# A change to a kernel

A Trainium2 kernel in raw Bass. Each change is traced through the code before it is run; then its result is given, and at the end why.

## The inputs

From the reference program:

~~~python
D_MODEL = 1024
BATCH = 1
SEQ = 512
DEPTH = 2
DEC_BATCH = 8
DEC_SEQ = 4
PAST_LEN = 4096
PAGE_SIZE = 128
D_FF = 2816
ML_HEADS = 4
ML_DK = 128
ML_DV = D_MODEL // ML_HEADS
GLA_HEADS = 4
GLA_DK = 128
GLA_DV = D_MODEL // GLA_HEADS
GLA_RANK = 16
GLA_TAU = 16.0
LRU_WIDTH = D_MODEL
LRU_BLOCKS = 8
LRU_BW = LRU_WIDTH // LRU_BLOCKS
LRU_C = 8.0
CONV_W = 4
CHUNK = 64
N_BRANCH = 3
EPS = 1e-6
ML_QK = ML_HEADS * ML_DK
GLA_QK = GLA_HEADS * GLA_DK
SPLITS = (ML_QK, ML_QK, D_MODEL, D_MODEL, 2 * ML_HEADS, GLA_QK, GLA_QK, D_MODEL, D_MODEL, GLA_RANK, LRU_WIDTH, LRU_WIDTH, N_BRANCH * D_MODEL)
D_IN = ML_QK * 2 + D_MODEL * 2 + 2 * ML_HEADS + GLA_QK * 2 + D_MODEL * 2 + GLA_RANK + LRU_WIDTH * 2 + N_BRANCH * D_MODEL
kernel_name = 'hybrid_mlstm_gla_rglru_macaron_step'
F32 = jnp.float32
~~~

The reference program's inputs, by name, type and shape:

~~~text
x_prompt: float32 [1, 512, 1024]
x_sample: float32 [8, 4, 1024]
state_mlstm_C: float32 [2, 8, 4, 256, 128]
state_mlstm_n: float32 [2, 8, 4, 128]
state_mlstm_m: float32 [2, 8, 4]
state_gla_S: float32 [2, 8, 4, 128, 256]
state_lru_h: float32 [2, 8, 1024]
state_lru_conv: float32 [2, 8, 3, 1024]
norm_ffn1: float32 [2, 1024]
w_ffn1_in: float32 [2, 1024, 5632]
w_ffn1_out: float32 [2, 2816, 1024]
norm_mix: float32 [2, 1024]
w_in: float32 [2, 1024, 11288]
b_ml_if: float32 [2, 8]
g_ml_norm: float32 [2, 1024]
w_gla_lr2: float32 [2, 16, 512]
b_gla_gate: float32 [2, 512]
g_gla_norm: float32 [2, 1024]
w_conv: float32 [2, 4, 1024]
b_conv: float32 [2, 1024]
w_lru_a: float32 [2, 8, 128, 128]
b_lru_a: float32 [2, 1024]
w_lru_i: float32 [2, 8, 128, 128]
b_lru_i: float32 [2, 1024]
lru_lambda: float32 [2, 1024]
w_out: float32 [2, 1024, 1024]
norm_ffn2: float32 [2, 1024]
w_ffn2_in: float32 [2, 1024, 5632]
w_ffn2_out: float32 [2, 2816, 1024]
norm_final: float32 [1024]
~~~

## The kernel

This version passes the check below. Parts that the changes do not touch are left out, as marked.

~~~python
from contextlib import ExitStack
import concourse.bass as bass
from concourse import mybir
F32 = mybir.dt.float32
F32R = mybir.dt.float32r
I32 = mybir.dt.int32
ALU = mybir.AluOpType
ACT = mybir.ActivationFunctionType
ds = bass.ds
P = 128
D = 1024
KT = D // P
DEPTH = 2
T = 512
SEQS, TS = 8, 4
NS = SEQS * TS
N = T + NS
HALF = N // 2
FF = 2816
HEADS = 4
DK = 128
DV = D // HEADS
C = 128
NC = T // C
EPS = 1e-6
NEG = -1e30
LEVELS = [64, 32, 16, 8, 4, 2, 1]
NL = len(LEVELS)
NLS = 2
# ... lines 30 to 43 left out
LAYER_BLOCKS = BLK_FFN2 + FFN_BLOCKS
# ... lines 45 to 47 left out
LAYER_TILES = TILE_FFN2 + FFN_TILES
V_MIX, V_FFN2, V_NEXT, V_GML, V_GGLA = 0, 8, 16, 24, 32
V_CONV, V_BCONV, V_BA, V_BI, V_LAM, V_BGLA = 40, 72, 80, 88, 96, 104
# ... lines 51 to 55 left out
def spread(ap, dim, n):
    shape = list(ap.shape)
    shape[dim] = n
    return ap.broadcast_to(shape)
class Chain:
    def __init__(self, eng, sem, ready):
        self.eng, self.sem, self.ready, self.n = eng, sem, ready, 0
        self.spare = eng.alloc_register(f"{sem.name}_spare")
        eng.reg_mov(self.spare, 1)
    def hold(self):
        self.eng.reg_alu(self.spare, self.spare, 1, ALU.max)
# ... lines 67 to 72 left out
    def link(self, ins):
        self.n += 1
        ins.then_inc(self.sem, 1)
        self.eng.wait_ge(self.sem, self.n)
CONST_LOADS = 10
def trunk(nc, x_T, w_up1, w_down1, w_mix, w_gates, w_o, w_up2, w_down2, vec, b_if, w_lr2, w_ra, w_ri, consts, level_masks,
          m0, c0, n0, s0, h0, conv0, o_y, o_pc, o_pm, o_ps, o_ph, o_pconv,
          o_sc, o_sn, o_sm, o_ss, o_sh, o_sconv, rows_dram):
    with ExitStack() as ctx:
        def sb(name, shape, dt=F32, where=ctx):
            return where.enter_context(nc.sbuf_tensor(name, shape, dt))
        def sem(name):
            return ctx.enter_context(nc.semaphore(name))
# ... lines 86 to 92 left out
        V = sb("vectors", [P, V_ALL])
        ones = sb("ones", [P, P])
        ident = sb("ident", [P, P])
        eps_t = sb("eps_t", [P, 1])
# ... lines 97 to 114 left out
        t8 = sb("t8", [P, SEQS])
# ... lines 116 to 125 left out
        heads = ExitStack()
# ... lines 127 to 129 left out
        heads = ExitStack()
        qT = sb("qT", [P, N], where=heads)
        kT = sb("kT", [P, N], where=heads)
        qs = sb("qs", [P, N], where=heads)
        val = sb("val", [P, NC + 1, DV + P], where=heads)
        seven = sb("seven", [P, NL, N], where=heads)
        wS = sb("wS", [P, N], where=heads)
        Kw = sb("Kw", [P, NC, P], where=heads)
        Kts = sb("Kts", [NS, P], where=heads)
        Kws = sb("Kws", [NS, SEQS, P], where=heads)
# ... lines 140 to 146 stand in the diff
        cols = sb("cols", [P, 8], where=heads)
        lr2 = sb("lr2", [P, P], where=heads)
        heads.close()
        lru = ExitStack()
        mh = sb("mh", [P, KT, N], F32R, lru)
# ... lines 152 to 158 stand in the diff
        tt = sb("tt", [P, N], where=lru)
        hseq = sb("hseq", [P, 2, N], where=lru)
# ... lines 161 to 173 left out
        Q = psum("mix", [P, 4, 512])
# ... lines 175 to 179 left out
        tile_free = sem("tile_free")
# ... lines 181 to 190 left out
        gate_in = sem("gate_in")
# ... lines 192 to 198 stand in the diff
        init_done = sem("init_done")
        a_rows = sem("a_rows_loaded")
# ... lines 201 to 215 stand in the diff
        l_act = sem("l_act")
# ... lines 217 to 220 left out
        RB, SI, EM, Ex = seven[:, 0:4, :], seven[:, 4, :], seven[:, 5, :], seven[:, 6, :]
        glr = xg[64:80, :]
        kh, bc, eb = sq, acc, sd
        def halves(ap):
            return ap.rearrange("p (a b) -> p a b", a=2)
        def banks(p):
            return p[:, :, 0:HALF]
# ... lines 228 to 313 left out
        def _(pe):
# ... lines 315 to 368 left out
            def value_tiles(t, j):
                for which, starts in enumerate(([c * C for c in range(NC)], [N - C])):
                    pe.wait_ge(tile_free, t + which + 1)
# ... lines 372 to 378 left out
                    mm.then_inc(tile_done, 1)
            def pair_block(n, t, j, after_first=None):
                block_ready(n)
                tile(t, 0, KT, 2 * P, 0, weights=(wh[:, j], wl[:, j]))
                if after_first:
                    after_first()
                tile(t + 1, 1, KT, 2 * P, P, weights=(wh[:, j], wl[:, j]))
            def gate_block(L):
# ... lines 387 to 391 left out
                for c in range(NC + 1):
                    tok = c * C if c < NC else N - C
                    mm = pe.matmul(Q[:, 2, c:c + 1], acc[:, tok:tok + C], ones[:, 0:1], start=True, stop=True)
                mm.then_inc(norm_sum, 1)
            def sample_states(b_, v, out_col, lhs_of):
                for s_ in range(SEQS):
                    mm = pe.matmul(Q[:, b_, out_col + s_ * TS:out_col + (s_ + 1) * TS], lhs_of(s_, v),
# ... lines 399 to 407 stand in the diff
                for h in range(2):
                    mm = pe.matmul(Q[:, b_ + h, 0:HALF], ones[:], src[:, h * HALF:(h + 1) * HALF], start=True, stop=True)
                mm.then_inc(done, 1)
            def mlstm_head(L, i):
# ... lines 412 to 414 left out
                pair_block(n, t, 0)
                block_ready(n + 1)
# ... lines 417 to 423 stand in the diff
                for c in range(NC):
                    sl = slice(c * C, (c + 1) * C)
                    pe.transpose(Q[:, 1, sl], kT[:, sl], ident[:])
                sm = slice(T, N)
                pe.matmul(Q[0:NS, 2, 0:NS], kT[:, sm], qT[:, sm], start=True, stop=True)
                pe.transpose(Q[0:NS, 2, NS:NS + P], kT[:, sm], ident[:])
                for c in range(NC + 1):
                    m = C if c < NC else NS
# ... lines 432 to 478 stand in the diff
                mm.then_inc(b_z, 1)
# ... lines 480 to 524 stand in the diff
                        for c in range(NC):
                            sl = slice(c * C, (c + 1) * C)
                            pe.matmul(Q[:, v, sl], val[:, c, vs], wS[:, sl], start=True, stop=c == 0)
                            if c:
                                pe.matmul(Q[:, v, sl], Cst[:, c - 1, vs], qs[:, sl], start=False, stop=True)
                    pe.wait_ge(b_cs, B * 16 + 16)
                    for v in range(2):
                        pe.matmul(Q[:, 2, v * NS:(v + 1) * NS], val[0:NS, NC, v * P:(v + 1) * P], wS[0:NS, sm],
# ... lines 533 to 556 stand in the diff
                pair_block(n, t, s0_)
                gates(0)
# ... lines 559 to 584 left out
        def _(act):
# ... lines 586 to 596 left out
            def ln_1p_exp_neg_abs(dst, src, done):
                chain.link(act.activation(dst, src, ACT.Abs))
                chain.link(act.activation(dst, dst, ACT.Exp, scale=-1.0))
                act.activation(dst, dst, ACT.Ln, bias=one_t[0:dst.shape[0], :]).then_inc(done, 1)
# ... lines 601 to 604 left out
            for m in range(KT):
                if m:
                    act.wait_ge(acc_ready, m)
                act.activation(sq[:], x[:, m, :], ACT.Square).then_inc(sq_ready, 1)
            def norm_root(k, tokens_too=False):
# ... lines 610 to 612 left out
                act.activation(halves(sd[:]), banks(Q[:, 0:2]), ACT.Sqrt, bias=eps_t[:],
                               scale=1.0 / D).then_inc(sd_ready, 1)
            def tile_taken(t):
                act.wait_ge(tile_free, t + 3)
            def squares(t, m):
                tile_taken(t)
                act.activation(sq[:], x[:, m, :], ACT.Square).then_inc(sq_ready, 1)
# ... lines 620 to 633 left out
            def gate_tiles(t):
# ... lines 635 to 652 stand in the diff
                act.wait_ge(a_rows, B * 16 + 16)
                act.activation(SI, RB[:, 1, :], ACT.Exp)
                act.activation(EM, RB[:, 2, :], ACT.Exp).then_inc(a_si, 1)
                act.wait_ge(state_stored, stored)
                act.dma_start(CS[:], c0[L, i]).then_inc(a_cs, 16)
                act.dma_start(nS[:, 0, :], n0[L, i]).then_inc(a_cs, 16)
                act.wait_ge(a_exin, B + 1)
                for c in range(NC):
                    sl = slice(c * C, (c + 1) * C)
                    act.activation(Ex[:, sl], Ex[:, sl], ACT.Exp, bias=cols[:, c:c + 1])
                act.activation(Ex[0:NS, T:N], Ex[0:NS, T:N], ACT.Exp, bias=cols[0:NS, NC:NC + 1]).then_inc(a_ex, 1)
                gates = gate_tiles(t + 4)
# ... lines 665 to 686 stand in the diff
                act.wait_ge(b_diff, B + 1)
                inv = 1.0 / 16.0
                act.activation(seven[:, 0:NL - NLS, 0:T], seven[:, 0:NL - NLS, 0:T], ACT.Exp, scale=inv)
                act.activation(seven[:, NL - NLS:NL, :], seven[:, NL - NLS:NL, :], ACT.Exp, scale=inv)
                act.activation(eb[:], bc[:], ACT.Exp, scale=inv)
# ... lines 692 to 706 stand in the diff
                def gates(j):
# ... lines 708 to 711 left out
                    act.activation(halves(ii[:]), banks(Q[:, 2:4]), ACT.Sigmoid,
                                   bias=V[:, ds(g + V_BI, 1)]).then_inc(l_sig, 1)
# ... lines 714 to 716 left out
                    act.activation(tt[:], rr[:], ACT.Tanh, scale=nc8[:, ds(c, 1)]).then_inc(l_at, 1)
                    act.wait_ge(l_min, k + 1)
                    act.activation(tt[:], tt[:], ACT.Sqrt).then_inc(l_mult, 1)
# ... lines 720 to 729 left out
            with act.Fori(0, DEPTH) as L:
# ... lines 731 to 737 left out
                act.dma_start(o_pm[L], m_out[:, 0:1]).then_inc(state_stored, 16)
# ... lines 739 to 747 stand in the diff
                with act.Fori(0, KT // 4) as i:
                    act.dma_start(wra[:], w_ra[L, i]).then_inc(l_w, 16)
                    act.dma_start(wri[:], w_ri[L, i]).then_inc(l_w, 16)
# ... lines 751 to 762 left out
        def _(dve):
# ... lines 764 to 767 left out
            def tile_ready(t):
                dve.wait_ge(tile_done, t + 3)
            def take(t, slot, dst, scale=None):
# ... lines 771 to 775 left out
                ins.then_inc(tile_free, 1)
                dve.wait_ge(tile_free, t + 3)
            def prepare(m, g_col, n_sq):
# ... lines 779 to 782 left out
                tt_(acc[:], acc[:], sq[:], ALU.add).then_inc(acc_ready, 1)
                dve.wait_ge(acc_ready, n_sq + 1)
            def residual(t, slot, m, scale):
                tile_ready(t)
                stt(halves(x[:, m, :]), banks(pair[slot]), scale, halves(x[:, m, :]),
                    ALU.mult, ALU.add).then_inc(tile_free, 1)
# ... lines 789 to 825 left out
            for l in range(DEPTH):
                s_ = slice(l * KT, (l + 1) * KT)
                lam = V[:, l * V_COLS + V_LAM:l * V_COLS + V_LAM + KT]
                link(ts_(t8[:, 0:KT], lam, -1.0, 0.0, ALU.mult, ALU.max))
                link(tt_(t8[:, 0:KT], t8[:, 0:KT], c8[:, s_], ALU.add))
                link(ts_(c8[:, s_], t8[:, 0:KT], -8.0, None, ALU.mult))
# ... lines 832 to 839 stand in the diff
            dve.wait_ge(lru_done, 1)
# ... lines 841 to 844 left out
            def gate_rows(L):
# ... lines 846 to 850 left out
                tt_(halves(glr), g[64:80], rs2[64:80], ALU.mult).then_inc(tile_free, GATE_TILES)
                link(ts_(R[4], R[4], bif[:, ds(L, 1), 0], None, ALU.add))
                ts_(R[5], R[5], bif[:, ds(L, 1), 1], None, ALU.add).then_inc(gate_in, 1)
# ... lines 854 to 870 left out
                sv = [r[:, T:N].rearrange("p (s t) -> p s t", t=TS) for r in R]
                link(tt_(sv[1], sv[0], spread(m0_.unsqueeze(2), 2, TS), ALU.add))
# ... lines 873 to 885 stand in the diff
                if kind == "silu":
                    link(tt_(Gm[:, v, :], Gm[:, v, :], tg[:], ALU.mult))
                if kind == "branch":
                    link(stt(Gm[:, v, :], Gm[:, v, :], V[:, ds(g_col, 1)], tg[:], ALU.mult, ALU.mult))
            def states(c_, width, dec, b_of, up, done, base):
                dve.wait_ge(up, base + (c_ + 1))
                src = Q[:, b_of(c_), 0:width]
                if c_ == 0:
                    ins = dve.tensor_copy(Cst[:, 0, 0:width], src)
                else:
# ... lines 896 to 922 stand in the diff
                chain.restart()
                take(t, 0, qT[:])
# ... lines 925 to 928 left out
                link(tt_(Ex[:, 0:T].rearrange("p (c t) -> p c t", c=NC),
# ... lines 930 to 937 stand in the diff
                dve.wait_ge(a_ex, B + 1)
# ... lines 939 to 941 left out
                link(tt_(Kw[:], Q[:, 1, :].rearrange("p (c t) -> p c t", c=NC),
                         spread(exv[:, :, C - 1:C], 2, P), ALU.mult))
# ... lines 944 to 982 stand in the diff
                chain.restart()
                dve.wait_ge(b_z, B + 1)
                z, l_, la = seven[:, 0, :], seven[:, 1, :], seven[:, 2, :]
                ts_(halves(z), banks(Q[:, 0:2]), V[:, ds(L * V_COLS + i + V_BGLA, 1)], None,
                    ALU.add).then_inc(b_zin, 1)
# ... lines 988 to 990 left out
                for l in range(NL):
# ... lines 992 to 997 left out
                    ins = tt_(ev[:, :, 0, :], mid, bv[:, :, 0, :], ALU.subtract)
# ... lines 999 to 1004 left out
                take(t, 0, qT[:], DK ** -0.5)
# ... lines 1006 to 1011 stand in the diff
                    for a, src in ((1, qT), (0, kT)):
                        sv = src[:, 0:m_].rearrange("p (n a h) -> p n a h", a=2, h=h_)
# ... lines 1014 to 1023 stand in the diff
                    ring(r)
                    av = wS[:, 0:T].rearrange("p (c t) -> p c t", c=NC)
                    src = Q[:, r % 4, :].rearrange("p (c t) -> p c t", c=NC)
                    if r == 0:
                        ins = tt_(av, src, spread(ident[:].unsqueeze(1), 1, NC), ALU.mult)
                    else:
                        chain.hold()
# ... lines 1031 to 1042 stand in the diff
                As = wS[0:NS, T:N]
                link(tt_(As, Q[0:NS, 1, 0:NS], ident[0:NS, 0:NS], ALU.mult))
                for e in range(NLS):
# ... lines 1046 to 1063 stand in the diff
                chain.restart()
                def at(j):
                    return i * 4 + (2 * j2 + j)
                def take_x(j):
# ... lines 1068 to 1071 left out
                    tt_(lxs[:, j, :, 3:3 + TS],
                        pair[j][:, 1, T - HALF:HALF].rearrange("p (s t) -> p s t", t=TS),
                        rstd[:, T:N].rearrange("p (s t) -> p s t", t=TS), ALU.mult).then_inc(tile_free, 1)
# ... lines 1075 to 1087 stand in the diff
                    ins.then_inc(l_xc, 1)
                    dve.tensor_copy(pcv[:, at(j), :], lxp[:, j, T:T + 3])
                    dve.tensor_copy(scv[:, at(j), :, :], lxs[:, j, :, TS:TS + 3])
                def recur(j):
                    k = pr * 2 + j
# ... lines 1093 to 1099 stand in the diff
                    starts = slice(T, N, TS)
                    link(tt_(t8[:], aa[:, starts], h0t[:, at(j), :], ALU.mult))
# ... lines 1102 to 1106 left out
                def take_y(v):
                    take(t + 2 + v, v, lyg[:, v, :])
# ... lines 1109 to 1116 stand in the diff
                for v in range(2):
# ... lines 1118 to 1125 left out
                dve.memset(t8[:], 0.0).then_inc(lru_done, 1)
                dve.wait_ge(lru_done, pr + 2)
            with dve.Fori(0, DEPTH) as L:
# ... lines 1129 to 1131 left out
                gate_rows(L)
# ... lines 1133 to 1143 stand in the diff
                    lru_pair(L, i, 0)
# ... lines 1145 to 1155 left out
            for m in range(KT):
                g = (DEPTH - 1) * V_COLS + V_NEXT + m
                stt(x[:, m, :], x[:, m, :], V[:, g:g + 1], rstd[:], ALU.mult, ALU.mult).then_inc(y_ready, 1)
# ... lines 1159 to 1163 left out
    xs = np.concatenate([a["x_prompt"][0], a["x_sample"].reshape(NS, D)])
# ... lines 1165 to 1171 left out
        first = 0
# ... lines 1173 to 1200 left out
    conv = a["w_conv"].reshape(DEPTH, 4 * D)
# ... lines 1202 to 1263 left out
~~~

## The check

Each version is built for the chip and then run in the instruction-level simulator with its race detector on. The run must end, and the outputs must be finite and agree with the reference within bounds. A version can fail by a data race, a semaphore race, a deadlock, NaN or inf, wrong values, a read of memory that it has not written, or a refusal by the build. The simulator fills memory that was never written with NaN and refuses most reads of bytes that still belong to an earlier tile. The race detector takes semaphore waits and drains, with what follows from them, as order. Queue order serves between TensorE's matmuls and transposes, except in the row-tile case below; on another engine it does not order a compute instruction's write after an earlier compute instruction's read, whatever the distance. It also counts as data races, when nothing orders them, two engines on one PSUM bank and 32-partition quadrant, reads included; two matmuls from different row tiles of one tiling mode into one bank and quadrant; and two Pool instructions in which different Q7 cores both read or both write the same 16 partitions, the cores being counted from each operand's start partition. A wait on an engine's compute instruction covers its earlier compute instructions. Most reads of SBUF or PSUM bytes last written under another tensor's name are refused, padding included.

## Change 1, to the kernel above

~~~diff
--- before.py
+++ after.py
@@ -140,7 +140,8 @@
         Cst = sb("Cst", [P, NC, DV + P], where=heads)
         CS = sb("CS", [P, SEQS, DV], where=heads)
         nS = sb("nS", [P, 2, SEQS], where=heads)
-        nB = sb("nB", [P, SEQS, P], where=heads)
+        qn = sb("qn", [P, NS], where=heads)
+        hsq = sb("hsq", [P, 2, N], where=heads)
         Hh = sb("Hh", [P, 2, N], where=heads)
         Gm = sb("Gm", [P, 2, N], where=heads)
         tg = sb("tg", [P, N], where=heads)
@@ -152,7 +153,7 @@
         ml = sb("ml", [P, KT, N], F32R, lru)
         lxp = sb("lxp", [P, 2, T + 3], where=lru)
         lxs = sb("lxs", [P, 2, SEQS, TS + 3], where=lru)
-        xc = sb("xc", [P, N], where=lru)
+        xc = sb("xc", [P, 2, N], where=lru)
         rr = sb("rr", [P, N], where=lru)
         ii = sb("ii", [P, N], where=lru)
         aa = sb("aa", [P, N], where=lru)
@@ -192,7 +193,9 @@
         gate_ln = sem("gate_ln")
         rows_ready = sem("rows_ready")
         rows_stored = sem("rows_stored")
-        head_done = sem("head_done")
+        root_done = sem("root_done")
+        head_samples = sem("head_samples")
+        heads_done = sem("heads_done")
         state_stored = sem("state_stored")
         gate_act = sem("gate_act")
         dve_chain, act_chain, pool_chain = sem("dve_chain"), sem("act_chain"), sem("pool_chain")
@@ -201,15 +204,14 @@
         a_cs = sem("a_state_loaded")
         a_si, a_exin, a_ex = sem("a_si"), sem("a_exp_in"), sem("a_exp")
         a_scores, a_kw, a_u, a_c = sem("a_scores"), sem("a_weights"), sem("a_update"), sem("a_state")
-        a_out, a_h, a_us, a_csd = sem("a_out"), sem("a_h"), sem("a_sample_update"), sem("a_sample_state")
+        a_den, a_out, a_h, a_us = sem("a_denominator"), sem("a_out"), sem("a_h"), sem("a_sample_update")
         a_mean, a_hc, a_sq, a_sqs = sem("a_mean"), sem("a_centred"), sem("a_squares"), sem("a_square_sum")
-        a_var, a_sd = sem("a_var"), sem("a_sd")
+        a_var = sem("a_var")
         b_lr, b_cs = sem("b_lr_loaded"), sem("b_state_loaded")
         b_z, b_zin, b_ln, b_diff, b_exp = sem("b_z"), sem("b_z_in"), sem("b_ln"), sem("b_diff"), sem("b_exp")
         b_fac, b_ring, b_took = sem("b_factors"), sem("b_ring_full"), sem("b_ring_took")
         b_u, b_c, b_out, b_h = sem("b_update"), sem("b_state"), sem("b_out"), sem("b_h")
-        b_us, b_csd, b_sq, b_sqs = sem("b_sample_update"), sem("b_sample_state"), sem("b_squares"), sem("b_square_sum")
-        b_var, b_sd = sem("b_var"), sem("b_sd")
+        b_us, b_sq, b_sqs, b_var = sem("b_sample_update"), sem("b_squares"), sem("b_square_sum"), sem("b_var")
         l_vec, l_w = sem("l_vectors_loaded"), sem("l_weights_loaded")
         l_xc, l_ri, l_sig, l_at, l_min, l_mult = (sem("l_conv"), sem("l_gates"), sem("l_sigmoids"), sem("l_decay"),
                                                   sem("l_mult_in"), sem("l_mult"))
@@ -399,9 +401,9 @@
                                    qs[:, T + s_ * TS:T + (s_ + 1) * TS], start=False, stop=s_ == SEQS - 1,
                                    skip_group_check=True)
                 return mm
-            def sample_updates(done):
-                for s_ in range(SEQS):
-                    mm = pe.matmul(Q[:, s_ // 2, s_ % 2 * DV:(s_ % 2 + 1) * DV], Kws[:, s_, :],
+            def sample_updates(half, done):
+                for e in range(SEQS // 2):
+                    mm = pe.matmul(Q[:, 2 + e // 2, e % 2 * DV:(e % 2 + 1) * DV], Kws[:, half * SEQS // 2 + e, :],
                                    val[0:NS, NC, 0:DV], start=True, stop=True)
                 mm.then_inc(done, 1)
             def column_sum(src, b_, done):
@@ -417,7 +419,8 @@
                 value_tiles(t + 2, 1)
                 pe.wait_ge(tile_free, t + 6)
                 pe.wait_ge(a_rows, B * 16 + 16)
-                pe.wait_ge(head_done, L * (2 * HEADS) + i + 1)
+                pe.wait_ge(root_done, L * (2 * HEADS) + i + 1)
+                pe.wait_ge(head_samples, L * (4 * HEADS) + i * 2 + 1)
                 for c in range(NC):
                     sl = slice(c * C, (c + 1) * C)
                     pe.matmul(Q[:, 0, sl], kT[:, sl], qT[:, sl], start=True, stop=True)
@@ -432,47 +435,45 @@
                     mm = pe.matmul(Q[0:m, 2, 200 + c:201 + c], RB[0:1, 3, c * C:c * C + m], ones[0:1, 0:1],
                                    start=True, stop=True)
                 mm.then_inc(a_scores, 1)
-                def update(c):
-                    sl = slice(0, DV + P)
-                    pe.matmul(Q[:, 3 - c % 2, sl], Kw[:, c, :], val[:, c, sl], start=True, stop=True).then_inc(a_u, 1)
-                def updates_01():
+                def updates():
                     pe.wait_ge(a_kw, B + 1)
-                    update(0)
-                    update(1)
-                pair_block(n + 2, t + 4, 0, updates_01)
-                for c in (2, 3):
-                    pe.wait_ge(a_c, B * NC + (c - 1))
-                    update(c)
-                def outputs():
-                    pe.wait_ge(a_c, B * NC + NC)
-                    for v in range(3):
-                        vs = slice(v * P, (v + 1) * P)
-                        for c in range(NC):
-                            sl = slice(c * C, (c + 1) * C)
-                            pe.matmul(Q[:, v, sl], val[:, c, vs], wS[:, sl], start=True, stop=c == 0)
-                            if c:
-                                pe.matmul(Q[:, v, sl], Cst[:, c - 1, vs], qs[:, sl], start=False, stop=True)
-                    pe.wait_ge(a_cs, B * 32 + 32)
-                    for v in range(3):
-                        pe.matmul(Q[:, 3, v * NS:(v + 1) * NS], val[0:NS, NC, v * P:(v + 1) * P], wS[0:NS, sm],
-                                  start=True, stop=False, skip_group_check=True)
-                        sample_states(3, v, v * NS, lambda s_, v_: CS[:, s_, v_ * P:(v_ + 1) * P] if v_ < 2
-                                      else nB[:, s_, :])
-                    pe.matmul(Q[:, 3, 3 * NS:3 * NS + SEQS], Kts[:], Ex[0:NS, T + TS - 1:N:TS],
-                              start=True, stop=True).then_inc(a_out, 1)
-                pair_block(n + 3, t + 6, 1, outputs)
-                pe.wait_ge(a_h, B + 1)
-                sample_updates(a_us)
-                pe.wait_ge(a_csd, B + 1)
-                column_sum(wS, 0, a_mean)
+                    for c in range(NC):
+                        pe.matmul(Q[:, c, 0:DV + P], Kw[:, c, :], val[:, c, :], start=True, stop=True).then_inc(a_u, 1)
+                pair_block(n + 2, t + 4, 0, updates)
+                def numerators(v):
+                    vs = slice(v * P, (v + 1) * P)
+                    for c in range(NC):
+                        sl = slice(c * C, (c + 1) * C)
+                        pe.matmul(Q[:, v, sl], val[:, c, vs], wS[:, sl], start=True, stop=c == 0)
+                        if c:
+                            pe.matmul(Q[:, v, sl], Cst[:, c - 1, vs], qs[:, sl], start=False, stop=True)
+                    pe.matmul(Q[:, 3, v * NS:(v + 1) * NS], val[0:NS, NC, vs], wS[0:NS, sm],
+                              start=True, stop=False, skip_group_check=True)
+                pe.wait_ge(a_c, B * NC + NC)
+                numerators(2)
+                pe.matmul(Q[:, 3, 2 * NS:3 * NS], ones[:], qn[:], start=False, stop=True,
+                          skip_group_check=True).then_inc(a_den, 1)
+                pe.wait_ge(a_cs, B * 32 + 32)
+                for v in range(2):
+                    numerators(v)
+                    sample_states(3, v, v * NS, lambda s_, v_: CS[:, s_, v_ * P:(v_ + 1) * P])
+                pe.matmul(Q[:, 3, 3 * NS:3 * NS + SEQS], Kts[:], Ex[0:NS, T + TS - 1:N:TS],
+                          start=True, stop=True).then_inc(a_out, 1)
+                def mean():
+                    pe.wait_ge(a_h, B + 1)
+                    column_sum(wS, 0, a_mean)
+                    sample_updates(0, a_us)
+                pair_block(n + 3, t + 6, 1, mean)
                 pe.wait_ge(a_sqs, B + 1)
-                column_sum(qs, 2, a_var)
+                column_sum(hsq[:, 0], 0, a_var)
+                pe.wait_ge(head_samples, L * (4 * HEADS) + i * 2 + 2)
+                sample_updates(1, a_us)
             def gla_head(L, i):
                 B = L * HEADS + i
                 n = L * LAYER_BLOCKS + i * HEAD_BLOCKS + (BLK_MIX + HEADS * HEAD_BLOCKS)
                 t = L * LAYER_TILES + i * HEAD_TILES + (TILE_MIX + GATE_TILES + HEADS * HEAD_TILES)
                 pe.wait_ge(b_lr, B * 16 + 16)
-                pe.wait_ge(head_done, L * (2 * HEADS) + HEADS + 1 + i)
+                pe.wait_ge(root_done, L * (2 * HEADS) + HEADS + 1 + i)
                 for h in range(2):
                     mm = pe.matmul(Q[:, h, 0:HALF], lr2[64:80, :], xg[64:80, h * HALF:(h + 1) * HALF],
                                    start=True, stop=True)
@@ -480,45 +481,37 @@
                 pair_block(n, t, 0)
                 block_ready(n + 1)
                 value_tiles(t + 2, 1)
-                pe.wait_ge(b_fac, B + 1)
+                sm = slice(T, N)
                 def ring(r):
                     if r >= 4:
                         pe.wait_ge(b_took, B * 10 + (r - 3))
                     return r % 4
-                def scores(r):
-                    q = ring(r)
+                def scores():
+                    pe.wait_ge(b_fac, B + 1)
+                    for r in range(NL + 1):
+                        q = ring(r)
+                        for c in range(NC):
+                            sl = slice(c * C, (c + 1) * C)
+                            lhs, rhs = (kT[:, sl], qT[:, sl]) if r == 0 else (seven[:, r - 1, sl], seven[:, r - 1, sl])
+                            mm = pe.matmul(Q[:, q, sl], lhs, rhs, start=True, stop=True)
+                        mm.then_inc(b_ring, 1)
+                    q = ring(NL + 1)
                     for c in range(NC):
                         sl = slice(c * C, (c + 1) * C)
-                        lhs, rhs = (kT[:, sl], qT[:, sl]) if r == 0 else (seven[:, r - 1, sl], seven[:, r - 1, sl])
-                        mm = pe.matmul(Q[:, q, sl], lhs, rhs, start=True, stop=True)
+                        mm = pe.transpose(Q[:, q, sl], kh[:, sl], ident[:])
                     mm.then_inc(b_ring, 1)
-                for r in range(4):
-                    scores(r)
-                def more_scores():
-                    for r in range(4, 8):
-                        scores(r)
-                pair_block(n + 2, t + 4, 0, more_scores)
-                q = ring(8)
+                    q = ring(NL + 2)
+                    pe.transpose(Q[0:NS, q, P:2 * P], kh[:, sm], ident[:])
+                    pe.matmul(Q[0:NS, q, 0:NS], kT[:, sm], qT[:, sm], start=True, stop=True)
+                    for e in range(NLS):
+                        lv = seven[:, NL - NLS + e, sm]
+                        mm = pe.matmul(Q[0:NS, q, (e + 1) * NS:(e + 2) * NS], lv, lv, start=True, stop=True)
+                    mm.then_inc(b_ring, 1)
+                pair_block(n + 2, t + 4, 0, scores)
+                pe.wait_ge(b_took, B * 10 + 10)
                 for c in range(NC):
-                    sl = slice(c * C, (c + 1) * C)
-                    mm = pe.transpose(Q[:, q, sl], kh[:, sl], ident[:])
-                mm.then_inc(b_ring, 1)
-                q = ring(9)
-                sm = slice(T, N)
-                pe.transpose(Q[0:NS, q, P:2 * P], kh[:, sm], ident[:])
-                pe.matmul(Q[0:NS, q, 0:NS], kT[:, sm], qT[:, sm], start=True, stop=True)
-                for e in range(NLS):
-                    lv = seven[:, NL - NLS + e, sm]
-                    mm = pe.matmul(Q[0:NS, q, (e + 1) * NS:(e + 2) * NS], lv, lv, start=True, stop=True)
-                mm.then_inc(b_ring, 1)
-                def update(c):
-                    pe.matmul(Q[:, 2 + c % 2, 0:DV], Kw[:, c, :], val[:, c, 0:DV], start=True, stop=True).then_inc(b_u, 1)
-                def updates_outputs():
-                    pe.wait_ge(b_took, B * 10 + 10)
-                    for c in range(NC):
-                        if c >= 2:
-                            pe.wait_ge(b_c, B * NC + (c - 1))
-                        update(c)
+                    pe.matmul(Q[:, c, 0:DV], Kw[:, c, :], val[:, c, 0:DV], start=True, stop=True).then_inc(b_u, 1)
+                def outputs():
                     pe.wait_ge(b_c, B * NC + NC)
                     for v in range(2):
                         vs = slice(v * P, (v + 1) * P)
@@ -533,24 +526,24 @@
                                   start=True, stop=False, skip_group_check=True)
                         mm = sample_states(2, v, v * NS, lambda s_, v_: CS[:, s_, v_ * P:(v_ + 1) * P])
                     mm.then_inc(b_out, 1)
-                pair_block(n + 3, t + 6, 1, updates_outputs)
-                pe.wait_ge(b_h, B + 1)
-                sample_updates(b_us)
-                pe.wait_ge(b_csd, B + 1)
+                pair_block(n + 3, t + 6, 1, outputs)
                 pe.wait_ge(b_sqs, B + 1)
-                column_sum(qs, 0, b_var)
+                column_sum(hsq[:, 0], 0, b_var)
+                sample_updates(0, b_us)
+                pe.wait_ge(head_samples, L * (4 * HEADS) + i * 2 + (2 * HEADS + 2))
+                sample_updates(1, b_us)
             def lru_pair(L, i, j2):
                 pr = L * (KT // 2) + i * 2 + j2
                 n = L * LAYER_BLOCKS + i * 6 + (BLK_MIX + 2 * HEADS * HEAD_BLOCKS + 3 * j2)
                 t = L * LAYER_TILES + i * 12 + (TILE_MIX + GATE_TILES + 2 * HEADS * HEAD_TILES + 6 * j2)
-                if j2 == 0:
-                    pe.wait_ge(l_w, L * 64 + i * 32 + 32)
                 def gates(j):
+                    if j2 == 0 and j == 0:
+                        pe.wait_ge(l_w, L * 64 + i * 32 + 32)
                     pe.wait_ge(l_xc, pr * 2 + (j + 1))
                     pe.wait_ge(l_sig, pr * 2 + (j + 1))
                     for w_, b_ in ((wra, 0), (wri, 2)):
                         for h in range(2):
-                            mm = pe.matmul(Q[:, b_ + h, 0:HALF], w_[:, 2 * j2 + j, :], xc[:, h * HALF:(h + 1) * HALF],
+                            mm = pe.matmul(Q[:, b_ + h, 0:HALF], w_[:, 2 * j2 + j, :], xc[:, j, h * HALF:(h + 1) * HALF],
                                            start=True, stop=True)
                     mm.then_inc(l_ri, 1)
                 s0_ = j2 % 2
@@ -635,18 +628,17 @@
                 for v in range(2):
                     tile_taken(t + v)
                     act.activation(Gm[:, v, :], tg[:], ACT.Sigmoid).then_inc(gate_act, 1)
-                yield
                 for v in range(2):
+                    yield
                     tile_taken(t + 2 + v)
                     act.activation(tg[:], tg[:], ACT.Sigmoid).then_inc(gate_act, 1)
-            def head_root(bank, done):
-                act.activation(halves(seven[:, 2, :]), banks(Q[:, bank:bank + 2]), ACT.Sqrt, bias=eps_t[:],
-                               scale=1.0 / DV).then_inc(done, 1)
+            def head_root():
+                act.activation(halves(hsq[:, 1, :]), banks(Q[:, 0:2]), ACT.Sqrt, bias=eps_t[:],
+                               scale=1.0 / DV).then_inc(root_done, 1)
             def mlstm_head(L, i):
                 B = L * HEADS + i
                 t = L * LAYER_TILES + i * HEAD_TILES + (TILE_MIX + GATE_TILES)
                 stored = L * (16 * STORES) + i * 48 + 32
-                act.wait_ge(head_done, L * (2 * HEADS) + i + 1)
                 act.wait_ge(rows_stored, L * 16 + 16)
                 act.dma_start(RB.rearrange("p a b -> p (a b)"),
                               spread(rows_dram[ds(i, 1), :], 0, P)).then_inc(a_rows, 16)
@@ -665,22 +657,23 @@
                 next(gates)
                 act.wait_ge(a_c, B * NC + NC)
                 act.dma_start(o_pc[L, i], Cst[:, NC - 1, 0:DV + 1]).then_inc(state_stored, 16)
+                next(gates)
+                act.wait_ge(a_hc, B + 1)
+                act.activation(hsq[:], Hh[:], ACT.Square).then_inc(a_sq, 1)
                 next(gates, None)
-                act.wait_ge(a_csd, B + 1)
+                act.wait_ge(a_var, B + 1)
+                head_root()
+                act.wait_ge(head_samples, L * (4 * HEADS) + i * 2 + 3)
                 act.dma_start(o_sc[L, i], CS[:]).then_inc(state_stored, 16)
                 act.dma_start(o_sn[L, i], nS[:, 1, :]).then_inc(state_stored, 16)
-                act.wait_ge(a_hc, B + 1)
-                act.activation(seven[:, 0:2, :], Hh[:], ACT.Square).then_inc(a_sq, 1)
-                act.wait_ge(a_var, B + 1)
-                head_root(2, a_sd)
-            def gla_head(L, i):
+            def gla_head(L, i, last=False):
                 B = L * HEADS + i
                 t = L * LAYER_TILES + i * HEAD_TILES + (TILE_MIX + GATE_TILES + HEADS * HEAD_TILES)
                 stored = L * (16 * STORES) + i * 32 + (32 + 48 * HEADS)
-                act.wait_ge(head_done, L * (2 * HEADS) + i + (HEADS + 1))
-                act.dma_start(lr2[64:80, :], w_lr2[L, i]).then_inc(b_lr, 16)
                 chain.restart()
                 act.wait_ge(b_zin, B + 1)
+                if not last:
+                    act.dma_start(lr2[64:80, :], w_lr2[L, i + 1]).then_inc(b_lr, 16)
                 ln_1p_exp_neg_abs(seven[:, 1, :], seven[:, 0, :], b_ln)
                 act.wait_ge(state_stored, stored)
                 act.dma_start(CS[:], s0[L, i]).then_inc(b_cs, 16)
@@ -692,15 +685,16 @@
                 act.activation(kh[:], kh[:], ACT.Exp, scale=inv).then_inc(b_exp, 1)
                 gates = gate_tiles(t + 4)
                 next(gates)
-                next(gates, None)
                 act.wait_ge(b_c, B * NC + NC)
                 act.dma_start(o_ps[L, i], Cst[:, NC - 1, 0:DV]).then_inc(state_stored, 16)
+                next(gates)
                 act.wait_ge(b_h, B + 1)
-                act.activation(seven[:, 0:2, :], Hh[:], ACT.Square).then_inc(b_sq, 1)
-                act.wait_ge(b_csd, B + 1)
+                act.activation(hsq[:], Hh[:], ACT.Square).then_inc(b_sq, 1)
+                next(gates, None)
+                act.wait_ge(b_var, B + 1)
+                head_root()
+                act.wait_ge(head_samples, L * (4 * HEADS) + i * 2 + (2 * HEADS + 3))
                 act.dma_start(o_ss[L, i], CS[:]).then_inc(state_stored, 16)
-                act.wait_ge(b_var, B + 1)
-                head_root(0, b_sd)
             def lru_pair(L, i, j2):
                 pr = L * (KT // 2) + i * 2 + j2
                 t = L * LAYER_TILES + i * 12 + (TILE_MIX + GATE_TILES + 2 * HEADS * HEAD_TILES + 6 * j2)
@@ -739,9 +733,11 @@
                 act.dma_start(o_sm[L], m_out[:, 1:]).then_inc(state_stored, 16)
                 with act.Fori(0, HEADS) as i:
                     mlstm_head(L, i)
-                with act.Fori(0, HEADS) as i:
+                act.dma_start(lr2[64:80, :], w_lr2[L, 0]).then_inc(b_lr, 16)
+                with act.Fori(0, HEADS - 1) as i:
                     gla_head(L, i)
-                act.wait_ge(head_done, L * (2 * HEADS) + (2 * HEADS + 1))
+                gla_head(L, HEADS - 1, last=True)
+                act.wait_ge(heads_done, L + 1)
                 act.wait_ge(state_stored, L * (16 * STORES) + 16 * (STORES - 4))
                 act.dma_start(h0t[:], h0[L]).then_inc(l_vec, 16)
                 act.dma_start(cv0[:], conv0[L]).then_inc(l_vec, 16)
@@ -832,8 +828,10 @@
                 link(ts_(nc8[:, s_], t8[:, 0:KT], 8.0, None, ALU.mult))
             dve.memset(t8[:], 0.0).then_inc(tile_free, 2)
             dve.wait_ge(tile_free, 2)
-            dve.memset(t8[:], 0.0).then_inc(head_done, 1)
-            dve.wait_ge(head_done, 1)
+            dve.memset(t8[:], 0.0).then_inc(root_done, 1)
+            dve.wait_ge(root_done, 1)
+            dve.memset(t8[:], 0.0).then_inc(head_samples, 1)
+            dve.wait_ge(head_samples, 1)
             dve.memset(t8[:], 0.0).then_inc(l_sig, 1)
             dve.wait_ge(l_sig, 1)
             dve.memset(t8[:], 0.0).then_inc(lru_done, 1)
@@ -873,13 +871,18 @@
                 link(dve.tensor_copy(m_out[:, 0:1], R[7][:, T - 1:T]))
                 dve.tensor_copy(m_out[:, 1:], R[7][:, T + TS - 1:N:TS]).then_inc(rows_ready, 1)
             def take_values(t):
+                take_prompt_values(t)
+                take_sample_values(t + 1)
+            def take_prompt_values(t):
                 tile_ready(t)
                 tt_(val[:, 0:NC, 0:DV], pair[0][:].rearrange("p a (b v) -> p (a b) v", b=2),
                     spread(rstdT[:, 0:NC].unsqueeze(2), 2, DV), ALU.mult).then_inc(tile_free, 1)
-                tile_ready(t + 1)
+                dve.wait_ge(tile_free, t + 3)
+            def take_sample_values(t):
+                tile_ready(t)
                 ts_(val[0:NS, NC, 0:DV], pair[1][C - NS:C, 0, 0:DV], rstdT[C - NS:C, NC:NC + 1], None,
                     ALU.mult).then_inc(tile_free, 1)
-                dve.wait_ge(tile_free, t + 4)
+                dve.wait_ge(tile_free, t + 3)
             def take_gate(L, i, t, slot, v, acts, kind, g_col):
                 take(t, slot, tg[:])
                 dve.wait_ge(gate_act, acts + 1)
@@ -896,27 +899,36 @@
                     ins = stt(Cst[:, c_, 0:width], Cst[:, c_ - 1, 0:width], dec(c_), src, ALU.mult, ALU.add)
                 ins.then_inc(done, 1)
                 dve.wait_ge(done, base + (c_ + 1))
-            def sample_states(decay):
-                for s_ in range(SEQS):
+            def sample_states(decay, half, updated, k_up, number):
+                dve.wait_ge(updated, k_up + 1)
+                for e in range(SEQS // 2):
+                    s_ = half * SEQS // 2 + e
                     k = T + s_ * TS + TS - 1
                     ins = stt(CS[:, s_, :], CS[:, s_, :], decay[:, k:k + 1],
-                              Q[:, s_ // 2, s_ % 2 * DV:(s_ % 2 + 1) * DV], ALU.mult, ALU.add)
-                return ins
-            def finish_head(L, i, sd_sem, sd_at, first, number):
-                dve.wait_ge(sd_sem, sd_at)
-                link(dve.reciprocal(seven[:, 3, :], seven[:, 2, :]))
-                r = spread(seven[:, 3, :].unsqueeze(1), 1, 2)
-                link(tt_(Hh[:], Hh[:], Gm[:], ALU.mult))
+                              Q[:, 2 + e // 2, e % 2 * DV:(e % 2 + 1) * DV], ALU.mult, ALU.add)
+                ins.then_inc(head_samples, 1)
+                dve.wait_ge(head_samples, number + 2)
+            def square_sum(squared, k, done):
+                dve.wait_ge(squared, k + 1)
+                tt_(hsq[:, 0, :], hsq[:, 0, :], hsq[:, 1, :], ALU.add).then_inc(done, 1)
+                dve.wait_ge(done, k + 1)
+            def merge_head(i, first, number, done=None):
+                dve.wait_ge(root_done, number + 2)
+                link(dve.reciprocal(hsq[:, 1, :], hsq[:, 1, :]))
+                r = spread(hsq[:, 1, :].unsqueeze(1), 1, 2)
                 mo_ = merged[:, ds(i * 2, 2), :]
                 if first:
-                    ins = tt_(mo_, Hh[:], r, ALU.mult)
+                    link(tt_(mo_, Hh[:], r, ALU.mult))
                 else:
                     link(tt_(Hh[:], Hh[:], r, ALU.mult))
                     ins = tt_(mo_, mo_, Hh[:], ALU.add)
-                ins.then_inc(head_done, 1)
-                dve.wait_ge(head_done, number + 2)
-            def mlstm_head(L, i):
+                    if done is None:
+                        link(ins)
+                    else:
+                        ins.then_inc(done, 1)
+            def mlstm_head(L, i, first=False):
                 B = L * HEADS + i
+                number = L * (2 * HEADS) + i
                 t = L * LAYER_TILES + i * HEAD_TILES + (TILE_MIX + GATE_TILES)
                 acts = L * (8 * HEADS) + i * 4
                 gcol = L * V_COLS + i * 2 + V_GML
@@ -930,8 +942,6 @@
                          RB[:, 0, 0:T].rearrange("p (c t) -> p c t", c=NC),
                          spread(neg_p[:].unsqueeze(1), 1, NC), ALU.add))
                 link(tt_(Ex[0:NS, T:N], RB[0:NS, 0, T:N], neg_s[:], ALU.add))
-                dve.wait_ge(a_cs, B * 32 + 32)
-                link(dve.tensor_copy(nB[:], spread(nS[:, 0, :].unsqueeze(2), 2, P)))
                 dve.wait_ge(a_scores, B + 1)
                 link(dve.tensor_copy(cols[0:NS, NC:NC + 1], Q[0:NS, 2, 200 + NC:201 + NC]))
                 dve.tensor_copy(cols[:, 0:NC], Q[:, 2, 200:200 + NC]).then_inc(a_exin, 1)
@@ -944,39 +954,40 @@
                 link(dve.tensor_copy(Kts[:], Q[0:NS, 2, NS:NS + P]))
                 tt_(Kws[:], spread(Kts[:].unsqueeze(1), 1, SEQS),
                     spread(Ex[0:NS, T + TS - 1:N:TS].unsqueeze(2), 2, P), ALU.mult).then_inc(a_kw, 1)
-                def state(c_):
-                    states(c_, DV + P, lambda c: SI[:, c * C + C - 1:(c + 1) * C], lambda c: 3 - c % 2,
-                           a_u, a_c, B * NC)
+                if not first:
+                    merge_head(i - 1, True, number - 1)
+                dve.wait_ge(a_cs, B * 32 + 32)
+                link(tt_(qn[:].rearrange("p (s t) -> p s t", t=TS), qs[:, T:N].rearrange("p (s t) -> p s t", t=TS),
+                         spread(nS[:, 0, :].unsqueeze(2), 2, TS), ALU.mult))
                 take_gate(L, i, t + 4, 0, 0, acts, "sigmoid", None)
-                state(0)
-                state(1)
+                for c in range(NC):
+                    states(c, DV + P, lambda c: SI[:, c * C + C - 1:(c + 1) * C], lambda c: c, a_u, a_c, B * NC)
                 take_gate(L, i, t + 5, 1, 1, acts + 1, "sigmoid", None)
-                state(2)
-                state(3)
-                take_gate(L, i, t + 6, 0, 0, acts + 2, "branch", gcol)
-                dve.wait_ge(a_out, B + 1)
+                dve.wait_ge(a_den, B + 1)
                 for sl, den in ((slice(0, T), Q[:, 2, :]), (slice(T, N), Q[:, 3, 2 * NS:3 * NS])):
                     link(stt(tg[:, sl], den, -1.0, EM[:, sl], ALU.mult, ALU.max))
                     link(tt_(tg[:, sl], tg[:, sl], den, ALU.max))
                 link(dve.reciprocal(tg[:], tg[:]))
+                link(tt_(nS[:, 1, :], nS[:, 0, :], SI[:, T + TS - 1:N:TS], ALU.mult))
+                dve.wait_ge(a_out, B + 1)
                 link(tt_(Hh[:, :, 0:T], Q[:, 0:2, :], spread(tg[:, 0:T].unsqueeze(1), 1, 2), ALU.mult))
                 link(tt_(Hh[:, :, T:N], Q[:, 3, 0:2 * NS].rearrange("p (v t) -> p v t", v=2),
                          spread(tg[:, T:N].unsqueeze(1), 1, 2), ALU.mult))
-                link(tt_(nS[:, 1, :], nS[:, 0, :], SI[:, T + TS - 1:N:TS], ALU.mult))
                 link(tt_(nS[:, 1, :], nS[:, 1, :], Q[:, 3, 3 * NS:3 * NS + SEQS], ALU.add))
                 tt_(wS[:], Hh[:, 0, :], Hh[:, 1, :], ALU.add).then_inc(a_h, 1)
-                take_gate(L, i, t + 7, 1, 1, acts + 3, "branch", gcol + 1)
-                dve.wait_ge(a_us, B + 1)
-                sample_states(SI).then_inc(a_csd, 1)
+                take_gate(L, i, t + 6, 0, 0, acts + 2, "branch", gcol)
                 dve.wait_ge(a_mean, B + 1)
                 for v in range(2):
                     ins = stt(halves(Hh[:, v, :]), banks(Q[:, 0:2]), -1.0 / DV, halves(Hh[:, v, :]), ALU.mult, ALU.add)
                 ins.then_inc(a_hc, 1)
-                dve.wait_ge(a_sq, B + 1)
-                tt_(qs[:], seven[:, 0, :], seven[:, 1, :], ALU.add).then_inc(a_sqs, 1)
-                finish_head(L, i, a_sd, B + 1, True, L * (2 * HEADS) + i)
-            def gla_head(L, i):
+                sample_states(SI, 0, a_us, B * 2, number * 2)
+                square_sum(a_sq, B, a_sqs)
+                take_gate(L, i, t + 7, 1, 1, acts + 3, "branch", gcol + 1)
+                link(tt_(Hh[:], Hh[:], Gm[:], ALU.mult))
+                sample_states(SI, 1, a_us, B * 2 + 1, number * 2 + 1)
+            def gla_head(L, i, first=False):
                 B = L * HEADS + i
+                number = L * (2 * HEADS) + i + HEADS
                 t = L * LAYER_TILES + i * HEAD_TILES + (TILE_MIX + GATE_TILES + HEADS * HEAD_TILES)
                 acts = L * (8 * HEADS) + i * 4 + 4 * HEADS
                 gcol = L * V_COLS + i * 2 + V_GGLA
@@ -1006,6 +1017,8 @@
                 take(t + 1, 1, kT[:])
                 dve.wait_ge(b_exp, B + 1)
                 for l in range(NL):
+                    if l == NL // 2:
+                        take_prompt_values(t + 2)
                     h_ = LEVELS[l]
                     m_ = N if l >= NL - NLS else T
                     ev = seven[:, l, 0:m_].rearrange("p (n a h) -> p n a h", a=2, h=h_)
@@ -1014,10 +1027,9 @@
                         tt_(ev[:, :, a, :], ev[:, :, a, :], sv[:, :, a, :], ALU.mult)
                 tt_(qs[:], qT[:], eb[:], ALU.mult)
                 link(tt_(kh[:], kh[:], kT[:], ALU.mult))
-                take_values(t + 2)
+                take_sample_values(t + 3)
                 dve.memset(t8[:], 0.0).then_inc(b_fac, 1)
-                def took():
-                    return B * 10
+                take_gate(L, i, t + 4, 0, 0, acts, "silu", None)
                 def ring(r):
                     dve.wait_ge(b_ring, B * 10 + (r + 1))
                 def level(r):
@@ -1031,12 +1043,8 @@
                         ins = dve.copy_predicated(av, spread(masks[:, r - 1, :].unsqueeze(1), 1, NC), src)
                     ins.then_inc(b_took, 1)
                     dve.wait_ge(b_took, B * 10 + (r + 1))
-                for r in range(4):
+                for r in range(NL + 1):
                     level(r)
-                take_gate(L, i, t + 4, 0, 0, acts, "silu", None)
-                for r in range(4, 8):
-                    level(r)
-                take_gate(L, i, t + 5, 1, 1, acts + 1, "silu", None)
                 ring(8)
                 dve.tensor_copy(Kw[:], Q[:, 0, :].rearrange("p (c t) -> p c t", c=NC)).then_inc(b_took, 1)
                 ring(9)
@@ -1046,18 +1054,19 @@
                     link(dve.copy_predicated(As, masks[0:NS, NL - NLS + e, 0:NS], Q[0:NS, 1, (e + 1) * NS:(e + 2) * NS]))
                 tt_(Kws[:], spread(Q[0:NS, 1, P:2 * P].unsqueeze(1), 1, SEQS),
                     spread(seqm[:].unsqueeze(2), 2, P), ALU.mult).then_inc(b_took, 1)
+                take_gate(L, i, t + 5, 1, 1, acts + 1, "silu", None)
+                for c in range(NC):
+                    states(c, DV, lambda c_: eb[:, c_ * C + C - 1:(c_ + 1) * C], lambda c_: c_, b_u, b_c, B * NC)
+                merge_head(HEADS - 1 if first else i - 1, first, number - 1)
                 take_gate(L, i, t + 6, 0, 0, acts + 2, "branch", gcol)
-                for c in range(NC):
-                    states(c, DV, lambda c_: eb[:, c_ * C + C - 1:(c_ + 1) * C], lambda c_: 2 + c_ % 2, b_u, b_c, B * NC)
                 dve.wait_ge(b_out, B + 1)
                 dve.tensor_copy(Hh[:, :, 0:T], Q[:, 0:2, :])
                 dve.tensor_copy(Hh[:, :, T:N], Q[:, 2, 0:2 * NS].rearrange("p (v t) -> p v t", v=2)).then_inc(b_h, 1)
+                square_sum(b_sq, B, b_sqs)
                 take_gate(L, i, t + 7, 1, 1, acts + 3, "branch", gcol + 1)
-                dve.wait_ge(b_us, B + 1)
-                sample_states(eb).then_inc(b_csd, 1)
-                dve.wait_ge(b_sq, B + 1)
-                tt_(qs[:], seven[:, 0, :], seven[:, 1, :], ALU.add).then_inc(b_sqs, 1)
-                finish_head(L, i, b_sd, B + 1, False, L * (2 * HEADS) + HEADS + i)
+                link(tt_(Hh[:], Hh[:], Gm[:], ALU.mult))
+                sample_states(eb, 0, b_us, B * 2, number * 2)
+                sample_states(eb, 1, b_us, B * 2 + 1, number * 2 + 1)
             def lru_pair(L, i, j2):
                 pr = L * (KT // 2) + i * 2 + j2
                 t = L * LAYER_TILES + i * 12 + (TILE_MIX + GATE_TILES + 2 * HEADS * HEAD_TILES + 6 * j2)
@@ -1075,13 +1084,13 @@
                     dve.wait_ge(tile_free, t + (j + 3))
                 def conv(j):
                     col = L * V_COLS + i * 4 + (2 * j2 + j)
-                    xs = xc[:, T:N].rearrange("p (s t) -> p s t", t=TS)
+                    xs = xc[:, j, T:N].rearrange("p (s t) -> p s t", t=TS)
                     w = [V[:, ds(col + (V_CONV + KT * a), 1)] for a in range(4)]
                     b = V[:, ds(col + V_BCONV, 1)]
-                    ts_(xc[:, 0:T], lxp[:, j, 0:T], w[0], b, ALU.mult, ALU.add)
+                    ts_(xc[:, j, 0:T], lxp[:, j, 0:T], w[0], b, ALU.mult, ALU.add)
                     link(ts_(xs, lxs[:, j, :, 0:TS], w[0], b, ALU.mult, ALU.add))
                     for a in range(1, 4):
-                        stt(xc[:, 0:T], lxp[:, j, a:a + T], w[a], xc[:, 0:T], ALU.mult, ALU.add)
+                        stt(xc[:, j, 0:T], lxp[:, j, a:a + T], w[a], xc[:, j, 0:T], ALU.mult, ALU.add)
                         ins = stt(xs, lxs[:, j, :, a:a + TS], w[a], xs, ALU.mult, ALU.add)
                         if a < 3:
                             link(ins)
@@ -1093,7 +1102,7 @@
                     dve.wait_ge(l_at, k + 1)
                     link(tt_(hseq[:, j, :], aa[:], aa[:], ALU.mult))
                     stt(tt[:], hseq[:, j, :], 1.0, tt[:], ALU.add, ALU.mult).then_inc(l_min, 1)
-                    link(tt_(ii[:], ii[:], xc[:], ALU.mult))
+                    link(tt_(ii[:], ii[:], xc[:, j, :], ALU.mult))
                     dve.wait_ge(l_mult, k + 1)
                     link(dve.memset(tt[:, 0:1], 1.0))
                     link(tt_(ii[:], ii[:], tt[:], ALU.mult))
@@ -1109,8 +1118,8 @@
                 take_x(0)
                 conv(0)
                 take_x(1)
+                conv(1)
                 recur(0)
-                conv(1)
                 take_y(0)
                 recur(1)
                 take_y(1)
@@ -1133,11 +1142,17 @@
                 dve.wait_ge(rows_ready, L + 1)
                 chain.restart()
                 link(dve.memset(val[:, :, DV:DV + P], 1.0))
-                with dve.Fori(0, HEADS) as i:
+                mlstm_head(L, 0, first=True)
+                chain.hold()
+                with dve.Fori(1, HEADS) as i:
                     mlstm_head(L, i)
-                with dve.Fori(0, HEADS) as i:
+                gla_head(L, 0, first=True)
+                chain.hold()
+                with dve.Fori(1, HEADS) as i:
                     gla_head(L, i)
                 chain.restart()
+                merge_head(HEADS - 1, False, L * (2 * HEADS) + (2 * HEADS - 1), heads_done)
+                dve.wait_ge(heads_done, L + 1)
                 dve.wait_ge(l_vec, L * 32 + 32)
                 link(dve.memset(lxp[:, :, 0:3], 0.0))
                 with dve.Fori(0, KT // 4) as i:
~~~

### Trace

1. The hunks, in order.
 - Buffers: `nB` (4096 B a partition) goes; `qn` (128 B) and `hsq` (4352 B) come, a net 384 B in `heads`. `xc` gains a second half (2176 B) in `lru`.
 - Semaphores: `head_done` is split into `root_done`, `head_samples` and `heads_done`. `a_den` is added. `a_csd`, `a_sd`, `b_csd` and `b_sd` go.
 - PE: `sample_updates` works in two halves on banks 2 and 3. In `mlstm_head` the updates use bank c, the denominator is issued first, and `mean` runs inside `pair_block(n + 3, ...)`. In `gla_head` all ten ring steps run inside one `pair_block`, with updates in bank c. The `l_w` wait moves.
 - ACT: `gate_tiles` yields once more, `head_root` writes `hsq[:, 1]`, the square goes to `hsq`, and `lr2` is loaded one head ahead.
 - DVE: there are two more initial increments, values are taken in two parts, sample states in two halves, and `merge_head` is deferred into the next head. `conv(1)` precedes `recur(0)`, and the first heads are peeled.

2. Space and shapes. The full SBUF total cannot be formed, since many allocations are left out. Growth is small. `qn` is `[P, NS]`, viewed as (8, 4), against `nS[:, 0, :]` spread over 4. The added product `ones.T @ qn` sums over 128 partitions and gives 32 columns, replacing the `nB` matmuls with the same arithmetic: sum over k of n[k,s]·q[k,s,t]. Both operands are F32 in SBUF.

3. `root_done` counts. The initial value is 1. For L=0, i=0, PE waits for 1; for i=1 it waits for 2, after one `head_root`. GLA i=0 waits for `HEADS + 1` = 5, four roots plus one. L=1, i=0 waits for 9. `merge_head` with `number - 1` for mLSTM i=1 has number 0 and waits for 2. The first GLA merge has number 3 and waits for 5. The final merge has number 7 and waits for 9. All are exact.

4. `head_samples` counts. Each head adds 2, so 16 per layer. mLSTM i=0: PE waits 1, DVE waits 2 after half 0, PE waits 2 before half 1, DVE waits 3, ACT waits 3 before storing `CS`. GLA i=0: number = 4, so DVE waits 10 and 11, PE waits 8 + 2 = 10, and ACT waits 11. L=1 starts at 17. `a_us` runs B·2+1, then B·2+2. These agree.

5. Is there a cycle at the mLSTM tail? PE issues tile t+6, waits on `a_h`, then issues the mean and half 0, then tile t+7. DVE raises `a_h` before taking t+6. ACT's second `next(gates)` serves t+6; its wait on `a_hc` is met after `a_mean`. DVE then takes half 0 and waits on `a_sq`, which ACT has issued. ACT's third `next` serves t+7. PE's `a_sqs` follows, then `a_var`, then half 1. No cycle. In the GLA head, `b_fac` precedes the take of t+4, and PE's `scores` sits after tile t+4, so every ring wait is fed.

6. Does `hsq` get overwritten before the deferred merge reads it? ACT's next Square waits on `a_hc` (mLSTM) or `b_h` (GLA). DVE raises both after `merge_head`, whose operations end in `link`. `Hh` is rewritten only after the merge, on DVE, with a linked wait between. `Gm` is read by the linked `Hh * Gm` before the next head's tile is freed to ACT. These close.

7. Banks for the mLSTM updates. PE writes banks 0 to 3 after `a_kw`, which follows DVE's reads of the scores, transposes and columns. DVE reads bank c in `states` after `a_u`, while PE writes other banks. The next PE write to `Q` waits for `a_c, B * NC + NC`. For B=0 that is 4, so all four reads are complete.

8. The split denominator. PE issues `numerators(2)`, which writes bank 2 and `Q[:, 3, 64:96]`. Then comes `pe.matmul(Q[:, 3, 2 * NS:3 * NS], ones[:], qn[:], ...).then_inc(a_den, 1)`. `qn` was written by DVE, linked, before `states` raised `a_c`, so its data is ordered. Accumulation holds: no `start=True` in bank 3 comes between the two bank-3 matmuls, and the later ones clear bits only after this group is done.

9. What follows on PE? `pe.wait_ge(a_cs, B * 32 + 32)`, then `numerators(0)`. That writes bank 0, then `Q[:, 3, 0:32]` through `pe.matmul(Q[:, 3, v * NS:(v + 1) * NS], val[0:NS, NC, vs], ...)`. Next come eight `sample_states` matmuls in bank 3, the same for v=1 in columns 32:64, and `Q[:, 3, 96:104]` with `a_out`. Every one spans 128 partitions, hence all four quadrants.

10. What does DVE do meanwhile? After `dve.wait_ge(a_den, B + 1)` it runs, for `(slice(T, N), Q[:, 3, 2 * NS:3 * NS])`, an `stt` and a `tt_` that read bank 3 at columns 64:96. Only later does it reach `dve.wait_ge(a_out, B + 1)`. `Q` is `[P, 4, 512]` of fp32 with 2048 B per index, so index 3 is one bank.

11. Could another wait order those two? `a_cs` is raised by ACT's loads, and DVE waited for the same count before writing `qn`. For B=0 it is 32 well before `a_den`, so it says nothing of DVE's reads. `a_c` is raised before the reads. No other PE wait stands before the bank-3 writes; the next, on `a_h`, comes after `a_out`. In the other direction DVE waits only for `a_den`, which does not cover the later matmuls. The columns are disjoint, but the Trainium skill's PSUM page says that TensorE writes and VectorE reads collide per bank and quadrant whatever the columns. This follows to the failure. Before the change, `dve.wait_ge(a_out, B + 1)` preceded these reads.

12. Remaining places. The GLA outputs (banks 0 to 2) are read after `b_out`; half 0 (banks 2, 3) is issued after `b_sqs`, which follows those reads. `column_sum(hsq[:, 0], 0, b_var)` finds banks 0 and 1 already read. The next `lr2` load waits on `b_zin`, after PE's `b_z` product has read the old one. With two halves, `conv(1)` no longer overwrites what `recur(0)` reads from `xc`.

13. Weighing. The counts, shapes and waits checked above close. The open fault is in the first mLSTM head and every later one: DVE's denominator reads of bank 3 and PE's numerator writes to bank 3 have no order on any schedule. The detector should report a PSUM bank conflict at layer 0, head 0, before any output is compared.

Verdict before the run: it fails with a data race (chance of passing: 4 in 100).

### Result

The version failed with a data race.

~~~text
PsumBankConflict: PSUM bank conflict (core 0): DVE READ(mix) and the earlier PE WRITE(mix) both use PSUM bank 7, partitions 0-31, and nothing orders them: the earlier instruction is PE instruction #3581 and engine DVE is only synchronized with PE instructions through #3565.
Prior Instruction I-2782 :  PE Matmult out=[dt.float32@mix_set+1564:[[2048, 128], [1, 4]]] in=[dt.float32@qs_set+540:[[544, 128], [1, 4]], dt.float32@CS_set+1792:[[2048, 128], [1, 128]]] start_tensor_calc=False stop_tensor_calc=True tile_size=(128, 128) tile_position=(0, 0) 
Current Instruction I-6943 : DVE TensorScalarPtr wait:S[dve_chain]>=11 out=[dt.float32@tg_set+512:[[544, 128], [1, 32]]] in=[dt.float32@mix_set+1600:[[2048, 128], [1, 32]], -1, dt.float32@seven_set+3232:[[3808, 128], [1, 32]]] op0=AluOpType.mult reverse0=False op1=AluOpType.max reverse1=False apply_transpose=False is_tensor_scalar_addr=False is_scalar_tensor_tensor=True is_tensor_tensor_scan=False negate_second_output=False  update:S[dve_chain]++1
Prior Instruction Traceback:
  File
~~~

## Trying a fix

Step 11 found this fault. PE's write at `mix` +1564, a `sample_states` matmul of `numerators(1)`'s turn, and DVE's `stt` read at +1600 share bank 7, `Q` index 3. DVE's synchronization reaches PE #3565, not #3581. The sample denominator needs `a_out`; only bank 2 may be read on `a_den`.

~~~diff
--- before.py
+++ after.py
@@ -966,9 +966,10 @@
                 dve.wait_ge(a_den, B + 1)
                 for sl, den in ((slice(0, T), Q[:, 2, :]), (slice(T, N), Q[:, 3, 2 * NS:3 * NS])):
+                    if sl.start == T:
+                        dve.wait_ge(a_out, B + 1)
                     link(stt(tg[:, sl], den, -1.0, EM[:, sl], ALU.mult, ALU.max))
                     link(tt_(tg[:, sl], tg[:, sl], den, ALU.max))
-                link(dve.reciprocal(tg[:], tg[:]))
+                    link(dve.reciprocal(tg[:, sl], tg[:, sl]))
                 link(tt_(nS[:, 1, :], nS[:, 0, :], SI[:, T + TS - 1:N:TS], ALU.mult))
-                dve.wait_ge(a_out, B + 1)
                 link(tt_(Hh[:, :, 0:T], Q[:, 0:2, :], spread(tg[:, 0:T].unsqueeze(1), 1, 2), ALU.mult))
                 link(tt_(Hh[:, :, T:N], Q[:, 3, 0:2 * NS].rearrange("p (v t) -> p v t", v=2),
~~~

After `a_den` PE writes only banks 0, 1 and 3 of `Q` until `a_h`, so the prompt denominator in bank 2 stays clear. The sample read now follows `a_out`, PE's last bank-3 write before its wait on `a_h`. PE does not need that read to reach `a_out`, so no cycle arises. Counts and space stay the same, and each `link` count is built as it is emitted. The remaining risk is a fault hidden later, in left-out lines or the deferred merge. Chance of passing: 80 in 100.

The patched version passed the check.

The pass confirms that, with the sample denominator's read behind `a_out`, the patch cures the fault; it was not run on a chip. One detail of the try's cause is false: "of `numerators(1)`'s turn". The write at +1564 is in columns 28 to 31 of `Q[:, 3]`, so it belongs to v=0. The try's "Counts and space stay the same" is also false for `dve_chain`: the reciprocal is now two linked instructions, so each mLSTM head adds one more increment. The semaphores between engines keep their counts. How `chain` restarts stands in left-out lines, and there the pass is the support. The sample denominator loses its early start; `nS[:, 1, :]`'s first product now waits too, and could stand before `a_out`.

## Why change 1 failed

The deciding rule is in the check and on the Trainium skill's PSUM page: two engines in one bank and quadrant collide, disjoint columns included. Before the change, `a_out` stood before all denominator reads and after every numerator write. A chip would be harmed where the accesses overlap in time (`PSUM_COLLISION`, mostly wrong data in colliding reads); that timing was not run.

The trace in hindsight. Steps 8 to 11 decided it: `a_den` is raised before the remaining bank-3 writes, and nothing orders DVE's read against them. The message confirms the bank, both engines and the direction.

Step 1 is false in one count: "there are two more initial increments". Two are added (`root_done`, `head_samples`) and `head_done`'s is removed, so the net is one more. Nothing later rests on it. Step 11 calls the wait on `a_h` PE's next one, but `pair_block` calls `block_ready` and `tile` before it, and their bodies are left out. Both calls come after `a_out`, so the finding does not rest on this.

The trace named no second fault, and the patched version's pass supports the closings in steps 3 to 7 and 12, whose lines it keeps. Step 13's "layer 0, head 0" is not stated by the message. Step 2 left the space sum open for want of left-out lines. Steps 5 and 7 also pass over some (the body of PE's `tile`, and the DVE lines after `dve.wait_ge(a_ex, B + 1)`); there the support is the patched version's pass.

To carry over. When a semaphore is moved earlier so that a reader can start on part of a PSUM bank, list every later write by the producer into that bank and quadrant, whatever its columns, up to the producer's first wait that covers those reads. A wait on something that the reader raised before its reads does not count. Each listed write must be ordered before the reads or after them.
